# A change to a kernel

A Trainium2 kernel in raw Bass. Each change is traced through the code before it is run; then its result is given, and at the end why.

## The inputs

From the reference program:

~~~python
D_MODEL = 1024
BATCH = 1
SEQ = 1024
DEPTH = 1
MIX_WIDTH = D_MODEL
ATTN_WIDTH = MIX_WIDTH // 2
POOL_WIDTH = MIX_WIDTH - ATTN_WIDTH
HEAD_DIM = 64
N_HEADS = ATTN_WIDTH // HEAD_DIM
POOL_WINDOWS = (2, 4, 8, 16)
N_POOL_GROUPS = len(POOL_WINDOWS)
POOL_GROUP = POOL_WIDTH // N_POOL_GROUPS
D_FF = 4 * D_MODEL
PLE_DIM = 256
Q_BLOCK = 128
LN_EPS = 1e-5
RMS_EPS = 1e-6
DN_ALPHA = float((2 * DEPTH) ** 0.25)
DN_BETA = float((8 * DEPTH) ** -0.25)
PROJ_WIDTH = 3 * ATTN_WIDTH + POOL_WIDTH
_first_inputs = first_inputs
_narrow_inputs = first_inputs
CHUNK = 64
MIX_WIDTH_2 = D_MODEL
CONV_CH = MIX_WIDTH_2 // 2
CONV_WIDTH = 31
CONV_GROUPS = 8
HGRN_WIDTH = MIX_WIDTH_2 - CONV_CH
HGRN_HEADS = 4
HGRN_DK = HGRN_WIDTH // HGRN_HEADS
HGRN_DV = HGRN_WIDTH // HGRN_HEADS
IN_COLS = 2 * CONV_CH + 4 * HGRN_WIDTH
D_FF_2 = 4 * D_MODEL
GN_EPS = 1e-5
_first_inputs_2 = second_inputs
_narrow_inputs_2 = second_inputs
N_MEM = 256
EPS = 1e-6
MLSTM_HEADS = 4
QKV_BLOCK = 4
def setup_inputs(seed=0):
    out = dict(first_inputs(seed))
    for name, value in second_inputs(seed + 1).items():
        if name != "x":
            out[name + "_2"] = value
    for name, value in third_inputs(seed + 2).items():
        if name != "x":
            out[name + "_3"] = value
    return out
def setup_inputs(seed=0):
    import zlib
    import numpy as np
    out = dict(_drawn_inputs(seed))
    spreads = {}
    factors = {'g_norm_3': 2.792, 'conv_b_3': 10.27, 'g_head_3': 5.899, 'g_mem_3': 2.978}
    for name, (base, spread) in spreads.items():
        noise = np.random.default_rng([zlib.crc32(name.encode()), seed]).standard_normal(out[name].shape)
        drawn = base * np.exp(spread * noise) if base else spread * noise
        out[name] = __import__('jax').numpy.asarray(drawn.astype(out[name].dtype))
    for name, factor in factors.items():
        out[name] = (out[name] * factor).astype(out[name].dtype)
    return out
~~~

## The kernel

This version passes the check below. Parts that the changes do not touch are left out, as marked.

~~~python
import numpy as np
import concourse.bass as bass
import concourse.mybir as mybir
F32 = mybir.dt.float32
F32R = mybir.dt.float32r
ALU = mybir.AluOpType
ACT = mybir.ActivationFunctionType
AX = mybir.AxisListType
P = 128
S = 1024
D = 1024
NT = S // P
NK = D // P
HALF = 512
COLS = 512
# ... lines 16 to 29 left out
        self.sem, self.n = sem, 0
# ... lines 31 to 34 left out
class Weights:
# ... lines 36 to 39 left out
        self.issued = 0
        self.used = 0
# ... lines 42 to 46 left out
    def load(self, eng, wbuf, ap):
        n = self.issued
        if n >= 2:
            eng.wait_ge(self.mm_done, self.ends[n - 2])
        k = ap.shape[1]
        dst = wbuf[:, n % 2, 0:k, 0:ap.shape[2]] if len(ap.shape) == 3 else wbuf[:, n % 2].rearrange("p (k h) n -> p k h n", h=2)
        eng.dma_start(dst, ap).then_inc(self.loaded[n % 2], 16)
        self.issued += 1
def chunk(w, c, rows=0):
    return w[rows:rows + D, c * COLS:(c + 1) * COLS].rearrange("(k p) n -> p k n", p=P)
def pe_chunk(pe, m, lhs, rhs, n_out, wait_before=None):
    wt = m.wt
# ... lines 59 to 61 left out
    for g in range(n_out):
        G = wt.outs
# ... lines 64 to 73 left out
def pe_feature_chunk(pe, m, xT, width=S, **kw):
# ... lines 75 to 78 left out
def pe_token_chunk(pe, m, xT, tiles=NT, **kw):
# ... lines 80 to 100 left out
def pe_split_chunk(pe, m, x, x_high, w_high, at, feature, first=False, wait_before=None, halves_first=False):
    wt = m.wt
    slot = m.wbuf[:, wt.used % 2]
    for g in range(8):
        pe.wait_ge(m.split_done, at - 1 if first and g == 0 else at)
        G = wt.outs
        pe.wait_ge(wt.bank_free, G + 1)
        if wait_before:
            wait_before(g)
        for k in range(NK):
            if feature:
                tile, half = (g % 4, g // 4) if halves_first else (g // 2, g % 2)
                w = [t[:, k, tile * P:(tile + 1) * P] for t in (w_high, slot)]
                v = [high_of(t, k, half * HALF, (half + 1) * HALF) for t in (x_high, x)]
                mm = split_products(m, pe, m.bank[:, G % NBANK, :], w, v, k == 0, k == NK - 1)
            else:
                low = x(k) if callable(x) else x[:, k, :]
                v = [high_of(x_high, k, g * P, (g + 1) * P), low[:, g * P:(g + 1) * P]]
                mm = split_products(m, pe, m.bank[:, G % NBANK, :], v, [t[:, k, :] for t in (w_high, slot)], k == 0, k == NK - 1)
        mm.then_inc(wt.mm_done, 1)
        wt.outs += 1
    wt.used += 1
# ... lines 123 to 128 left out
class Norm:
    def __init__(self, m, name, eps, gain, offset, hi):
        self.m, self.eps, self.gain, self.offset, self.hi = m, eps, gain, offset, hi
        self.var_ready, self.root_ready, self.rows_ready, self.turned, self.copied, self.high, self.x_low, self.w_low_done = (
            m.sem(f"{name}_{s}") for s in ("var_ready", "root_ready", "rows_ready", "turned", "copied", "high", "x_low", "w_low"))
# ... lines 134 to 173 left out
    def tensor(self, pe, i):
        m = self.m
        pe.wait_ge(self.rows_ready, i + 1)
        for g in range(2):
# ... lines 178 to 182 left out
            t.then_inc(self.turned, 1)
# ... lines 184 to 207 left out
    def scalar_copy(self, act, i):
        m = self.m
        for k in range(NK):
            if k % 4 == 0:
                act.wait_ge(self.turned, 2 * i + k // 4 + 1)
            ins = act.activation(m.xT[:, k, i * P:(i + 1) * P], m.bank[:, 6 + k // 4, (k % 4) * P:(k % 4 + 1) * P],
                                 ACT.Identity, scale=self.gain[:, k:k + 1], bias=self.offset[:, k:k + 1])
            if k % 4 == 3:
                ins.then_inc(self.copied, 1)
# ... lines 217 to 225 left out
def pool_steps(m, pool, u, g, w, buf_a, buf_b, diff_ready):
    src, bufs, d = u[:, g, :], [buf_a, buf_b], 1
    while d < w:
# ... lines 229 to 231 left out
        pool.tensor_tensor(dst[:, d:S], src[:, d:S], src[:, 0:S - d], ALU.add).then_inc(m.pool_link.sem, 1)
# ... lines 233 to 244 left out
def add_product(dve, m, i, n, base):
    x = m.X[:, i, n * COLS:(n + 1) * COLS]
    G = base + i
    dve.wait_ge(m.wt.mm_done, G + 1)
    return dve.tensor_tensor(x, x, m.bank[:, G % NBANK, :], ALU.add)
class Modulation:
    UNITS, FIRST, BUFS = 24, 14, 7
    N = 2 * P
# ... lines 253 to 285 stand in the diff
            dve.scalar_tensor_tensor(total, w[:, k, :], self.m.c_act[:, k:k + 1], total, op0=ALU.mult,
                                     op1=ALU.add).then_inc(self.step if k < NK - 1 else self.done, 1)
# ... lines 288 to 294 stand in the diff
        m = self.m
        dve.tensor_tensor(m.mod[:, c0:c1], m.bank[:, bank, c0:c1], m.cols("b_ada", c0, c1 - c0), ALU.add).then_inc(self.taken, 1)
# ... lines 297 to 329 stand in the diff
    wt.plan([8, 8])
    base = wt.outs
    F.early, norm.lead = norm, F
    F.place(wt.used + 2, base + 16)
    x_high, w_high = m.R[1], [quarter(m.R[4], 0), m.extra[:].rearrange("p (k n) -> p k n", n=COLS)]
    n0 = wt.used
    ready, x_upper = m.sem("mix_out_1_w_split"), m.sem("mix_out_1_x_upper")
    M = m.modulation
    with nc.Block() as block:
        @block.sync
        def _(sp):
            for n in range(3, 7):
                M.load(sp, n)
            sp.wait_ge(M.done, 3)
            wt.load(sp, m.wbuf, chunk(a.w_out, 1))
            for i in range(4, NT):
                sp.dma_start(m.X[:, i, :], a.x0_spill[i]).then_inc(x_upper, 16)
            for n in range(7, M.FIRST):
                M.load(sp, n)
            wt.load(sp, m.wbuf, following[0])
# ... lines 350 to 352 left out
            wt.load(sp, m.wbuf, following[1])
            F.lead_sync(sp)
        @block.tensor
        def _(pe):
            TURN_AFTER = {0: (0,), 1: (1, 2), 2: (3, 4), 3: (5,), 4: (6,), 6: (7, 8), 7: (9,), 8: (10, 11), 9: (12, 13)}
            def products(c, before=None):
                slot = m.wbuf[:, (n0 + c) % 2]
                for g in range(NT):
                    G = wt.outs
# ... lines 362 to 379 left out
        def _(dve):
# ... lines 381 to 384 left out
            def add(i, n):
                G = base + NT * n + i
# ... lines 387 to 415 left out
            for i in range(NT):
                if i == 4:
                    dve.wait_ge(M.turned, M.FIRST)
# ... lines 419 to 431 left out
class SevenProducts:
# ... lines 433 to 441 left out
    def __init__(self, m, name, a, regions, first, scaled=False):
        self.m, self.name, self.scaled = m, name, scaled
# ... lines 444 to 450 left out
        self.stored = sems("stored_even", "stored_odd")
# ... lines 452 to 454 left out
        self.evicted, self.u_added = sems("evicted", "u_added")
# ... lines 456 to 477 left out
        self.w_high = [R4[:, r:r + 2, :].rearrange("p a (b n) -> p (a b) n", n=2 * P) for r in at]
# ... lines 479 to 482 left out
        self.total = [piece(XH, 7, 0), piece(XH, 7, 1)] + ([spare[:, 0, :], spare[:, 1, :]] if scaled else gb)
# ... lines 484 to 493 left out
        self.n0, self.base = n0, base
# ... lines 495 to 518 left out
        half, tile = g // 4, g % 4
# ... lines 520 to 560 left out
        sem, need = self.chunk_in(1 + i // 2)
# ... lines 562 to 576 left out
    def w_low(self, dve, i, parts):
        m = self.m
        for n in parts:
# ... lines 580 to 584 left out
            ins = low_part(m, dve, self.s_high[i % 2][n - 1], self.s_low[i % 2][n - 1])
# ... lines 586 to 598 left out
        for squares, tile, half in ((1, 0, 0), (2, 1, 0), (3, 2, 0), (4, 3, 0), (6, 1, 1)):
# ... lines 600 to 649 left out
        return sum(self.slice_of(k)[1] in ("P5", "P7", "P6", "P4") for k in range(n + 1))
def seven_product_feed_forward(nc, m, F, w_up, w_down, following, tail, x_spill, gain_offset=None, ahead=None):
    wt, piece, block_of = m.wt, F.piece, F.block
    n0, base = F.n0, F.base
# ... lines 654 to 661 left out
    M = m.modulation
    def stage(i):
        return F.stage[i % 2]
    def stored_after(i):
        return 16 * sum(7 if k < 12 else 4 for k in range(i % 2, i + 1, 2))
    with nc.Block() as block:
        @block.sync
        def _(sp):
            def store(sem, dst, src):
                sp.dma_start(dst, src).then_inc(sem, 16)
            def load_chunk(c):
# ... lines 673 to 676 left out
                sp.dma_start(m.wbuf[:, F.chunk_slot(c)], chunk(w_up, c)).then_inc(F.chunk_in(c)[0], 16)
            def store_pair(i, of=("C22", "C11", "C12", "C21")):
                pc, sem = stage(i), F.stored[i % 2]
                spill = [F.left_spill[t, 2 + i] for t in range(7)] if i < 12 else None
                for c in of:
# ... lines 682 to 688 left out
                    if i < 12:
                        if c == "C21":
                            for n_sum, (t, p) in enumerate(((3, 4), (4, 5), (5, 3), (6, 6))):
                                sp.wait_ge(F.h_sum, 4 * i + n_sum + 1)
                                store(sem, spill[t], pc[p])
                        store(sem, spill[{"C11": 0, "C21": 1, "C22": 2}[c]], pc[at])
                    else:
                        tile, half = {"C11": (0, 0), "C12": (0, 1), "C21": (1, 0), "C22": (1, 1)}[c]
                        store(sem, F.end_spill[2 * (i - 12) + tile][:, half * HALF:(half + 1) * HALF], pc[at])
# ... lines 698 to 706 left out
            for q in range(2):
                h, pc = F.first_h, F.first_sum
                spill = [F.left_spill[t, q] for t in range(7)]
# ... lines 710 to 729 left out
            for s in range(2):
                sp.wait_ge(F.stored[s], stored_after(12 - s))
# ... lines 732 to 750 left out
            if F.scaled:
# ... lines 752 to 755 left out
            for n in range(8, F.SLICES):
                if F.scaled and 9 <= n < 13:
                    load_row(n - 5)
                if F.scaled and n == 13:
                    load_raw(2, 0)
                if F.scaled and 14 <= n < 18:
# ... lines 762 to 772 left out
                if n == 52:
# ... lines 774 to 785 stand in the diff
                    sp.dma_start(end_h_low, F.end_spill.rearrange("t p n -> p t n")).then_inc(F.end_h_in, 16)
                load_left(n)
            wt.issued += 8
            sp.wait_ge(F.ready, F.SLICES)
            for i in [] if F.scaled else range(NT):
# ... lines 791 to 799 stand in the diff
                sp.wait_ge(tail.x_ready, i + 1)
                sp.dma_start(x_spill[i], m.X[:, i, :]).then_inc(m.half_out[i // 4], 16)
            wt.load(sp, m.wbuf, following[1])
# ... lines 803 to 870 left out
        def _(dve):
# ... lines 872 to 988 left out
                    due.setdefault(min(F.SLICES - 1, last + (4 + g if last + 7 < F.WIDE else 2 + g // 2)), []).append((Q, g))
            for n in range(2, F.SLICES):
# ... lines 991 to 998 stand in the diff
                if 37 <= n < 41:
# ... lines 1000 to 1017 left out
            dve.wait_ge(F.u_added, 12)
# ... lines 1019 to 1030 left out
        def _(act):
# ... lines 1032 to 1037 left out
            def p1(i):
                if i >= 2:
                    act.wait_ge(F.stored[i % 2], stored_after(i - 2))
# ... lines 1041 to 1105 left out
class FirstGates:
    LEAD = 3
    ORDER = [(0, 0), (0, 1), (0, 2), (0, 3), (1, 0), (0, 4), (1, 1), (0, 5),
             (1, 2), (0, 6), (1, 3), (0, 7), (1, 4), (1, 5), (1, 6), (1, 7)]
    def __init__(self, m, n0, base):
        self.m, self.n0, self.base = m, n0, base
        self.x_high, self.w_high = m.R[3], [quarter(m.R[4], h) for h in range(2)]
# ... lines 1113 to 1116 left out
    def load(self, sp, a):
        sp.dma_start(self.p_rows, a.p[0, 0].rearrange("(i p) n -> p i n", p=P)).then_inc(self.p_in, 16)
        sp.dma_start(self.w_ple, a.w_ple[0].rearrange("(k p) n -> p k n", p=P)).then_inc(self.p_in, 16)
# ... lines 1120 to 1143 left out
def per_layer_embedding(nc, m, a, G, following, V):
    wt = m.wt
    tail = Tail(m, "ln3", "layer norm", m.mod[:, 8:16], m.mod[:, 0:8], at=0)
    tail.xh, tail.junk = ([m.extra[:, (2 * n + b) * D:(2 * n + b + 1) * D] for b in range(2)] for n in range(2))
    x_high, w_high, ORDER = G.x_high, G.w_high, G.ORDER
    AHEAD = 12
    wt.plan([AHEAD, 16 - AHEAD])
    base, n0, split0 = wt.outs, wt.used, m.splits
    assert base == G.base and n0 == G.n0
    V.early = tail
    V.place(n0 + 2, base + 16, w_high[0])
    tail.split_ahead(V, V.n0, lambda i: x_high[:, :, i * P:(i + 1) * P], w_high[0])
    turned, copied, ple_done, ple_free = (m.sem(f"ple_{x}") for x in ("turned", "copied", "done", "bank_free"))
    p_in, p_rows, w_ple = G.p_in, G.p_rows, G.w_ple
    gate_ready, gated = G.gate_ready, G.gated
    gb = m.R[2][:, 0:2, :]
# ... lines 1160 to 1166 stand in the diff
            def spill(i):
                sp.wait_ge(tail.x_ready, i + 1)
                sp.dma_start(a.x_spill[i], m.X[:, i, :]).then_inc(m.spilled, 16)
            sp.wait_ge(turned, 4)
            for at, v in ((0, a.ln3_g), (1, a.ln3_b)):
                sp.dma_start(gb[:, at, :], v.partition_broadcast(P)).then_inc(gb_in, 16)
            wt.load(sp, m.wbuf, following[0])
            for i in range(6):
                spill(i)
            wt.load(sp, m.wbuf, following[1])
            for i in range(6, NT):
                spill(i)
        @block.tensor
        def _(pe):
            def turn_p():
                pe.wait_ge(p_in, 32)
                for k in range(2):
                    for half in range(2):
# ... lines 1185 to 1190 left out
                        t.then_inc(turned, 1)
            def ple(q):
                c, g = ORDER[q]
                if q >= 2:
                    pe.wait_ge(ple_free, q - 1)
                for k in range(2):
# ... lines 1197 to 1212 stand in the diff
                    pe.wait_ge(copied, 4)
                    for n in range(4):
                        ple(n)
                    pe.wait_ge(m.split_done, split0 + 1)
                if q >= 4:
                    ple(q)
                if q in TURN_BEFORE:
                    tail.turn(pe, TURN_BEFORE[q])
                G.product(pe, q)
            wt.used += 2
            wt.outs += 16
            for n in range(4):
                tail.turn(pe, 4 + n)
                V.lead_tensor(pe, n)
        @block.vector
        def _(dve):
            def take(q):
                c, i = ORDER[q]
                x = m.X[:, i, c * COLS:(c + 1) * COLS]
                dve.wait_ge(gate_ready, q + 1)
                dve.wait_ge(ple_done, q + 1)
                dve.tensor_tensor(gate[q % 4], gate[q % 4], m.bank[:, 4 + q % 2, :], ALU.mult).then_inc(ple_free, 1)
                dve.wait_ge(ple_free, q + 1)
                m.dve_link(dve, dve.tensor_tensor(x, x, gate[q % 4], ALU.add))
                dve.sem_inc(gated, 1)
            residual = m.norm_2.residual
            residual(dve, 0)
            split_weights(dve, m, n0 + 1, w_high[1])
# ... lines 1241 to 1248 stand in the diff
            def norm(i):
                tail.norm(dve, i, gb[:, 0, :], gb[:, 1, :])
            for q in range(4, 13):
                c, i = ORDER[q]
                take(q)
# ... lines 1254 to 1261 left out
            take(13)
# ... lines 1263 to 1267 left out
            take(14)
# ... lines 1269 to 1280 left out
        def _(act):
            for n in range(4):
                act.wait_ge(turned, n + 1)
# ... lines 1284 to 1307 left out
class Tail:
    LAG = 3
    splits_x = False
    def __init__(self, m, name, kind, gain, offset, gate=None, at=1):
        self.m, self.kind, self.gain, self.offset, self.gate, self.name = m, kind, gain, offset, gate, name
        self.stat_ready, self.root_ready, self.x_ready, self.x_root, self.rows_ready, self.turned, self.copied = (
            m.sem(f"{name}_{s}") for s in ("stat_ready", "root_ready", "x_ready", "x_root", "rows_ready", "turned", "copied"))
# ... lines 1315 to 1319 left out
    def split_ahead(self, lead, n, hi, w_high):
        m = self.m
        self.splits_x, self.lead, self.w_n, self.hi, self.w_high = True, lead, n, hi, w_high
        self.x_high, self.x_low, self.w_high_done, self.w_low_done = (
            m.sem(f"{self.name}_{s}") for s in ("x_high", "x_low", "w_high", "w_low"))
# ... lines 1325 to 1328 left out
    def to_high(self, dve, i):
        dve.wait_ge(self.copied, 2 * i + 2)
        high_part(self.m, dve, self.hi(i), self.tile(i)).then_inc(self.x_high, 1)
# ... lines 1332 to 1389 left out
    def rows(self, dve, i):
# ... lines 1391 to 1393 left out
        if i >= 2:
            dve.wait_ge(self.turned, 2 * i - 2)
        m.dve_link(dve, dve.reciprocal(xr[:, 2:3], xr[:, 1:2]))
        dve.tensor_scalar(self.xh[i % 2], m.X[:, i, :], xr[:, 2:3], None, ALU.mult).then_inc(self.rows_ready, 1)
    def turn(self, pe, i):
        m = self.m
        pe.wait_ge(self.rows_ready, i + 1)
        for g in range(2):
            if i >= 1:
                pe.wait_ge(self.copied, 2 * i + g - 1)
            for k in range(4):
                t = pe.transpose(m.bank[:, 6 + g, k * P:(k + 1) * P],
                                 self.xh[i % 2][:, (4 * g + k) * P:(4 * g + k + 1) * P], m.ident)
            t.then_inc(self.turned, 1)
# ... lines 1408 to 1430 left out
    def scalar_copy(self, act, i):
        m = self.m
        for k in range(NK):
            if k % 4 == 0:
                act.wait_ge(self.turned, 2 * i + k // 4 + 1)
            ins = act.activation(m.xT[:, k, i * P:(i + 1) * P], m.bank[:, 6 + k // 4, (k % 4) * P:(k % 4 + 1) * P],
                                 ACT.Identity, scale=self.gain[:, k:k + 1],
                                 bias=self.offset[:, k:k + 1] if self.offset is not None else 0.0)
            if k % 4 == 3:
                ins.then_inc(self.copied, 1)
# ... lines 1441 to 1458 left out
class FirstProjection:
# ... lines 1460 to 1462 left out
        self.n0, self.base, self.w_high = n0, base, w_high
    def product(self, pe, n):
        m, half, tile = self.m, n // 4, n % 4
        pe.wait_ge(m.wt.bank_free, self.base + n + 1)
        for k in range(NK):
            w = [t[:, k, tile * P:(tile + 1) * P] for t in (self.w_high, m.wbuf[:, self.n0 % 2])]
            v = [t[:, k, half * HALF:(half + 1) * HALF] for t in (self.x_high, m.xT)]
# ... lines 1470 to 1476 left out
class FirstValues(FirstProjection):
    def take(self, act, n):
        m, o = self.m, n % 4
        act.wait_ge(m.wt.mm_done, self.base + n + 1)
        act.activation(self.val[:, o, (n // 4) * HALF:(n // 4 + 1) * HALF], m.bank[:, (self.base + n) % NBANK, :],
                       ACT.Identity, bias=m.c("b_in_2", o)).then_inc(m.wt.bank_free, 1)
    def lead_scalar(self, act, n):
        self.take(act, n)
def project_2(nc, m, a, V, following):
    wt = m.wt
    wt.plan([8] * 6)
    base = wt.outs
    val, gate = m.R[2][:, 0:4, :], m.R[2][:, 4:8, :]
    q, fl, iv, g = m.R[3][:, 0:4, :], m.R[3][:, 4:8, :], m.i2, m.R[4][:, 4:8, :]
    irow = m.gb[:, 0, 0:HALF]
    irow_in, gated, tap = m.sem("b_i_in"), m.sem("conv_input"), m.sem("conv_tap")
# ... lines 1493 to 1505 stand in the diff
                wt.load(sp, m.wbuf, ap)
        @block.tensor
        def _(pe):
            pe.wait_ge(V.early.x_low, NT)
            for g in range(LEAD, 8):
# ... lines 1511 to 1517 stand in the diff
            for n in range(TAKEN, 8):
                V.take(act, n)
# ... lines 1520 to 1526 stand in the diff
                    act.activation(iv[:, o, :], src, ACT.Copy).then_inc(wt.bank_free, 1)
# ... lines 1528 to 1541 left out
        def _(dve):
            def split(c):
                if c == 4:
                    dve.wait_ge(wt.mm_done, base + 16)
                if c == 5:
# ... lines 1547 to 1553 stand in the diff
                dve.wait_ge(gated, k + 1)
                dve.tensor_scalar(gate[:, k, :], val[:, k, :], m.c("w_dw", (CONV_W - 1) * 4 + k), m.c("b_dw", k),
# ... lines 1556 to 1561 stand in the diff
                    dve.wait_ge(tap, n - 3)
                    y = gate[:, k, lag:S]
                    dve.scalar_tensor_tensor(y, val[:, k, 0:S - lag], m.c("w_dw", (CONV_W - 1 - lag) * 4 + k), y,
                                             op0=ALU.mult, op1=ALU.add).then_inc(tap, 1)
                    n += 1
def group_norm_and_hgrn(nc, m, a):
    wt = m.wt
# ... lines 1569 to 1571 left out
    ex = m.extra[:].rearrange("p (b s) -> p b s", s=S)
# ... lines 1573 to 1607 left out
    with nc.Block() as block:
# ... lines 1609 to 1620 left out
        def _(pe):
# ... lines 1622 to 1665 left out
            def turn(h):
                pe.wait_ge(s.ks_ready, h * NL + NL)
                if h == 0:
                    pe.wait_ge(s.gn_root, 8)
                else:
                    pe.wait_ge(s.ors_ready, 2 * h)
                for half in range(2):
                    for c in range(4):
                        t0 = (4 * half + c) * P
                        mm = pe.transpose(m.bank[:, 6 + half, c * P:(c + 1) * P], KN[:, t0:t0 + P], m.ident)
                    mm.then_inc(s.ke_turned, 1)
# ... lines 1677 to 1693 left out
            def sums(h):
# ... lines 1695 to 1720 left out
        def _(act):
# ... lines 1722 to 1744 left out
            def turned(h):
# ... lines 1746 to 1804 left out
        def _(dve):
# ... lines 1806 to 1863 left out
            def take(h, l):
                L = h * NL + l
                dve.wait_ge(s.att_done, L + 1)
                if L >= 1:
                    dve.wait_ge(s.masked, L)
                if l == 0 and h >= 1:
                    dve.wait_ge(s.av_done, h)
                dve.copy_predicated(att.rearrange("p (c t) -> p c t", t=P), where[:, l:l + 1, :].broadcast_to([P, NT, P]),
                                    m.bank[:, 2 * (L % 2):2 * (L % 2) + 2, :].rearrange("p b (c t) -> p (b c) t", t=P))\
                    .then_inc(s.masked, 1)
# ... lines 1874 to 1931 left out
def mix_out_2(nc, m, a, following, F):
    wt = m.wt
    tail = Tail(m, "post_mix", "gated rms", m.mod[:, 32:40], m.mod[:, 24:32], gate=m.gb[:, 0, :], at=0)
    x_high, w_high = m.R[1], [m.extra[:].rearrange("p (k n) -> p k n", n=COLS), quarter(m.R[4], 1)]
    wt.plan([8, 8])
    base, split0 = wt.outs, m.splits
    F.early = tail
    F.place(wt.used + 2, base + 16)
    tail.split_ahead(F, wt.used + 2, lambda i: m.R[2][:, :, i * P:(i + 1) * P], F.first_w_high)
    with nc.Block() as block:
# ... lines 1942 to 1956 left out
        def _(dve):
# ... lines 1958 to 1963 left out
            for n in range(2):
                for i in range(NT):
                    G = base + 8 * n + i
# ... lines 1967 to 1975 left out
N_MEM = 256
# ... lines 1977 to 1982 left out
class FirstQueries(FirstProjection):
# ... lines 1984 to 1986 left out
    def take(self, act, n):
        m = self.m
        act.wait_ge(m.wt.mm_done, self.base + n + 1)
        act.activation(self.dest(m, n), m.bank[:, (self.base + n) % NBANK, :], ACT.Copy,
                       scale=A_DIM ** -0.5 if n < 8 else 1.0).then_inc(m.wt.bank_free, 1)
# ... lines 1992 to 1997 left out
def project_attention(nc, m, a, Q, following):
    wt = m.wt
    wt.plan([8] * 4)
    base = wt.outs
# ... lines 2002 to 2006 left out
    tables_in, swapped, turned = m.sem("rope_tables_in"), m.sem("rope_swapped"), m.sem("rope_turned")
    spare = m.extra[:].rearrange("p (k n) -> p k n", n=COLS)
    w_high = [None, quarter(m.R[3], 0), quarter(m.R[3], 1), quarter(m.R[4], 0)]
    n0, split0 = wt.used, m.splits
    LEAD, TAKEN = 4, 3
    with nc.Block() as block:
# ... lines 2013 to 2057 left out
        def _(dve):
            def turn(u):
                h = slice((u // 4 % 2) * HALF, (u // 4 % 2 + 1) * HALF)
                dve.wait_ge(swapped, u + 1)
                dve.tensor_tensor(tmp[u % 2], m.bank[:, 4 + u % 2, :], sin[:, h], ALU.mult).then_inc(m.dve_link.sem, 1)
                m.dve_link.n += 1
                m.dve_link(dve, dve.tensor_tensor(part(u), part(u), cos[:, h], ALU.mult))
                dve.tensor_tensor(part(u), part(u), tmp[u % 2], ALU.add).then_inc(turned, 1)
# ... lines 2066 to 2077 left out
def dilated_attention(nc, m, a, chunks, following):
    wt = m.wt
# ... lines 2080 to 2083 left out
    SB, PT = [T[:, 1, :], T[:, 2, :]], [T[:, 3, :], T[:, 4, :]]
    stage = [T[:, 5, 0:HALF], T[:, 5, HALF:S]]
    F = Names()
    F.n0, F.base, F.split0 = wt.used, wt.outs, m.splits
# ... lines 2088 to 2093 left out
    F.feature = [f for _, f in chunks]
# ... lines 2095 to 2097 left out
    F.high = [[spare[:, j, :] for j in range(NK)], rest]
# ... lines 2099 to 2101 left out
    N = len(units)
    tab, s_done, max_ready, exp_ready, scaled, turned, copied, o_done, y_ready = (
        m.sem(f"da_{x}") for x in ("table_in", "scores", "max", "exp", "scaled", "turned", "copied", "out_done", "out"))
    F.w_high_ready, F.w_split, staged, m.stage_out = (
        m.sem("da_w_high_ready"), m.sem("da_w_split"), m.sem("da_staged"), [m.sem(f"da_stage_out_{b}") for b in range(2)])
    halves = lambda t: 1 if t < 4 else 2
    turns = [sum(halves(t) for _, t in units[:n + 1]) for n in range(N)]
    st = m.da_stat
    with nc.Block() as block:
# ... lines 2111 to 2126 left out
        def _(pe):
# ... lines 2128 to 2140 left out
            def turn(n, g):
                h, t = units[n]
                if g == 0:
                    pe.wait_ge(scaled, n + 1)
                    if n >= 1:
                        pe.wait_ge(copied, turns[n - 1])
                else:
                    pe.wait_ge(copied, turns[n] - 1)
                for j in range(4 * g, min(t + 1, 4 * g + 4)):
                    mm = pe.transpose(m.bank[:, TURN_BANK, (j % 4) * P:(j % 4 + 1) * P],
                                      SB[n % 2][:, j * P:(j + 1) * P], m.ident)
                mm.then_inc(turned, 1)
# ... lines 2153 to 2181 left out
        def _(act):
# ... lines 2183 to 2190 left out
            for n in range(N + 2):
# ... lines 2192 to 2198 left out
                if n < NG:
# ... lines 2200 to 2204 left out
                    else:
                        if n >= GATE:
                            ins = act.activation(stage[n % 2], m.bank[:, 6 + n % 2, :], ACT.Tanh, scale=0.5)
                        else:
                            ins = act.activation(stage[n % 2], m.bank[:, 6 + n % 2, :], ACT.Copy)
# ... lines 2210 to 2277 left out
def cross_attention(nc, m, a, following):
    wt = m.wt
    wt.plan([4, MEM_T, 8])
    base = wt.outs
    qx, y, yd = m.R[2][:, 0:4, :], m.R[2][:, 4:8, :], m.R[3][:, 4:8, :]
    y_high = m.R[1]
    w_high = [m.extra[:].rearrange("p (k n) -> p k n", n=COLS), quarter(m.R[3], 0)]
# ... lines 2285 to 2289 left out
    SB, PT = [T[:, 6, :], T[:, 7, :]], [T[:, 0, :], T[:, 1, :]]
    xs = m.xa_stat
    rows, turned, copied, s_done, max_ready, exp_ready, p_ready, w_turned, w_copied, o_done = (
        m.sem(f"xa_{x}") for x in ("rows", "turned", "copied", "scores", "max", "exp",
                                   "weights", "w_turned", "w_copied", "out_done"))
# ... lines 2295 to 2298 left out
    n0 = wt.used
# ... lines 2300 to 2304 left out
    with nc.Block() as block:
# ... lines 2306 to 2331 left out
        def _(pe):
# ... lines 2333 to 2343 left out
            def mem_values(i):
                G = wt.outs
# ... lines 2346 to 2353 left out
            def product(g):
                G = wt.outs
# ... lines 2356 to 2378 left out
            def turn(t):
                pe.wait_ge(p_ready, t + 1)
                for g in range(2):
                    if t:
                        pe.wait_ge(w_copied, 2 * (t - 1) + g + 1)
                    for j in range(4):
                        mm = pe.transpose(m.bank[:, 4 + g, j * P:(j + 1) * P],
                                          SB[t % 2][:, (4 * g + j) * P:(4 * g + j + 1) * P], m.ident)
                    mm.then_inc(w_turned, 1)
# ... lines 2388 to 2413 left out
        def _(act):
# ... lines 2415 to 2425 left out
            for n in range(4):
                G = base + n
# ... lines 2428 to 2509 left out
    wt = m.wt
    wt.plan([8])
    base = wt.outs
# ... lines 2513 to 2518 left out
    rows, rows2 = m.gb[:, 0, :], m.gb[:, 1, :]
# ... lines 2520 to 2534 left out
    s.v_ready, s.gates_done, s.spilled = (
        m.sem("ml_v_ready"), m.sem("ml_gates_done"), [m.sem(f"ml_spilled_{b}") for b in range(2)])
    s.sx_ready = m.sem("ml_sx_ready")
    w_high = quarter(m.R[3], 0)
    n0, split0 = wt.used, m.splits
# ... lines 2540 to 2760 left out
def mlstm(nc, m, a, following):
    wt = m.wt
    wt.plan([8] * 2)
    base = wt.outs
    n0, split0 = wt.used, m.splits
# ... lines 2766 to 2770 left out
    w_high = [v[:, :, 0:COLS], m.extra[:].rearrange("p (k n) -> p k n", n=COLS)]
# ... lines 2772 to 2807 left out
    s.y_high, s.y_split, s.w_high, s.w_split = (
        m.sem("mx_y_high"), m.sem("mx_y_split"), m.sem("mx_w_high"), m.sem("mx_w_split"))
    s.x_ready, s.x_root, s.final, s.g_final_in = (
        m.sem("mo_x_ready"), m.sem("mo_x_root"), m.sem("mo_final"), m.sem("mo_g_final_in"))
    stored = [m.sem(f"stored_{b}") for b in range(2)]
    units = [(j, h) for j in range(NT) for h in range(M_HEADS)]
    N = len(units)
# ... lines 2815 to 2831 left out
    with nc.Block() as block:
# ... lines 2833 to 2860 left out
        def _(pe):
# ... lines 2862 to 2873 left out
            def turns(n):
                j, h = units[n]
                if n >= 2 and n - 2 < NU:
                    pe.wait_ge(s.kg_ready, n - 1)
                elif n >= 2:
                    pe.wait_ge(s.kg_ready, NU)
                if n - 2 >= TURN:
                    pe.wait_ge(s.headed, n - 1 - TURN)
                if n >= TURN:
                    turn_h(n - TURN)
                if n < NU:
                    for c in range(2):
                        mm = pe.transpose(m.bank[:, n % 2, c * P:(c + 1) * P],
                                          k[:, 2 * h + c, j * P:(j + 1) * P], m.ident)
                    mm.then_inc(s.k_turned, 1)
# ... lines 2889 to 2934 left out
            def products(c, g):
                G = wt.outs
# ... lines 2937 to 2957 left out
        def _(act):
# ... lines 2959 to 2986 left out
            def head(u):
                j, h = units[u]
                act.wait_ge(s.h_turned, u + 1)
                for c in range(2):
                    ins = act.activation(y[:, 2 * h + c, j * P:(j + 1) * P], turn_place(u, c), ACT.Copy,
# ... lines 2992 to 3033 left out
        def _(dve):
# ... lines 3035 to 3102 left out
            def close(j):
                dve.wait_ge(s.skipped, j + 1)
                dve.wait_ge(s.z_in[j % 2], 32 * (j // 2 + 1))
                for n in range(2):
                    part = tile(y, j)[:, 4 * n:4 * n + 4, :]
                    ins = dve.scalar_tensor_tensor(part, part, 0.5, z_of(j, n), op0=ALU.mult, op1=ALU.mult)
# ... lines 3109 to 3175 left out
    wt = m.wt
# ... lines 3177 to 3194 left out
        mm = split_products(m, pe, m.bank[:, 6 + n % 2, :], w, v, k == 0, k == NK - 1)
    mm.then_inc(wt.mm_done, 1)
def embed_attention_1(nc, m, a, following):
    wt = m.wt
# ... lines 3199 to 3201 left out
    rows = m.R[2][:, 0, 0:3 * P].rearrange("p (a n) -> p a n", n=P)
# ... lines 3203 to 3262 left out
    rows_in, rows_turned, x_out = m.sem("b1_rows_in"), m.sem("b1_rows_turned"), m.sem("b1_x_out")
# ... lines 3264 to 3268 left out
    s.weights, s.turned, s.copied, s.av_done = (m.sem(f"a1_{x}") for x in ("weights", "turned", "copied", "values_done"))
    s.ones, s.scanned = m.sem("a1_ones"), m.sem("a1_scanned")
# ... lines 3271 to 3277 left out
    M = m.modulation
    with nc.Block() as block:
# ... lines 3280 to 3316 left out
        def _(pe):
# ... lines 3318 to 3368 left out
            def turn(i):
                n, c, gi, t, odd, w, at, top = where(i)
                pe.wait_ge(s.weights, i + 1)
                if i >= 2:
                    pe.wait_ge(s.copied, i - 1)
                for j in range(w // P):
                    mm = pe.transpose(m.bank[:, 4 + i % 2, j * P:(j + 1) * P], hit[n % 3][:, at + j * P:at + (j + 1) * P], m.ident)
                mm.then_inc(s.turned, 1)
# ... lines 3377 to 3389 left out
            def sums(gi):
# ... lines 3391 to 3434 left out
        def _(act):
# ... lines 3436 to 3477 left out
            def take(gi):
                pair, half = groups[gi]
                act.wait_ge(s.av_done, last_part[gi] + 1)
                if gi >= 1:
                    act.wait_ge(s.mixed, gi)
                act.activation(sq, m.bank[:, 6 + gi % 2, :], ACT.Square).then_inc(s.sq_ready, 1)
                act.activation(mixT[:, pair, half * HALF:(half + 1) * HALF], m.bank[:, 6 + gi % 2, :], ACT.Copy).then_inc(s.out_taken, 1)
# ... lines 3485 to 3689 left out
    half = ROPE_DIM // 2
# ... lines 3691 to 3713 left out
def build(nc, a):
    with nc.allow_non_contiguous_dma(reason="weight chunks"):
        def sem(name):
            return nc.alloc_semaphore(name)
# ... lines 3718 to 3720 left out
        m.sem, m.pe = sem, nc.tensor
        m.wt = Weights(nc, sem)
# ... lines 3723 to 3729 left out
        m.R = [sb_split(f"region{r}", NK, S) for r in range(5)]
        m.wbuf = sb_split("weight_chunks", 2, NK, COLS)
        m.gb = sb_split("gain_offset", 2, D)
        m.cst = sb_split("constants", 7, P)
        m.extra = sb_split("extra", 4 * S)
        m.ident, m.ones, m.cap, m.headmean = (m.cst[:, t, :] for t in (0, 1, 5, 6))
# ... lines 3736 to 3739 left out
        m.bank = nc.alloc_psum_tensor("banks", [P, 8, HALF], F32)
# ... lines 3741 to 3747 left out
        m.c_act, m.mod, m.xroot, m.lbt = sb("silu_c", 8)[:], sb("modulation", 48)[:], sb("x_root", 2, 3)[:], sb("lower_bound", 12)[:]
# ... lines 3749 to 3763 left out
        m.mask4, m.blk, m.wgate = sb("mask4", 32)[:], sb("blocks", 3, NK, 4)[:], sb("w_gate", 24, 8)[:]
        m.chunk_gain, m.chunk_decay = (m.poolfix[:, 2 * b:2 * b + 2, :].rearrange("p a n -> p (a n)") for b in range(2))
# ... lines 3766 to 3772 stand in the diff
        m.half_out = [m.spilled, sem("x_upper_half_out")]
        m.mix_out = [sem(f"x_after_mix_out_{b}") for b in range(2)]
        a.left_spill = nc.dram_tensor("left_spill", (7, 14, P, HALF), F32, kind="Internal").ap()
        a.end_spill = nc.dram_tensor("end_spill", (4, P, S), F32, kind="Internal").ap()
        a.x_spill = nc.dram_tensor("x_spill", (NT, P, D), F32, kind="Internal").ap()
        m.cols = lambda name, k, n: m.col[:, where[name] + k:where[name] + k + n]
        stages(nc, m, a)
def name_regions(m):
    m.X, m.xT, m.Y = m.R[0], m.R[1], m.R[3]
# ... lines 3782 to 3784 left out
    m.R[a], m.R[b] = m.R[b], m.R[a]
    name_regions(m)
def stages(nc, m, a):
    own = nc.snapshot_sems()
    m.mix_high, m.mix_split, m.wout_split = m.sem("b1_mix_high"), m.sem("b1_mix_split"), m.sem("b1_w_out_split")
    m.x_again, m.modulation = m.sem("b1_x_again"), Modulation(m, a)
    first = nc.snapshot_sems()
    embed_attention_1(nc, m, a, [chunk(a.w_out, 0)])
# ... lines 3793 to 3795 left out
    mix_out_1(nc, m, a, [chunk(a.w_up, c) for c in range(2)], ff_1)
# ... lines 3797 to 3803 left out
    values.x_high, values.val = m.R[3], m.R[2][:, 0:4, :]
# ... lines 3805 to 3816 left out
    queries.early, queries.x_high = tail_2, m.R[2]
# ... lines 3818 to 3837 left out
    a.ln3_b, a.c_2, a.w_ada_2 = t["ln3_b"][0], t["c_2"][0], t["w_ada_2"][0]
    a.b_ada_2, a.g_pre_mix_2, a.w_in_2 = t["b_ada_2"][0], t["g_pre_mix_2"][0], t["w_in_2"][0]
# ... lines 3840 to 3884 left out
~~~

## The check

Each version is built for the chip and then run in the instruction-level simulator with its race detector on. The run must end, and the outputs must be finite and agree with the reference within bounds. A version can fail by a data race, a semaphore race, a deadlock, NaN or inf, wrong values, a read of memory that it has not written, or a refusal by the build. The simulator fills memory that was never written with NaN and refuses most reads of bytes that still belong to an earlier tile.

## Change 1, to the kernel above

~~~diff
--- before.py
+++ after.py
@@ -253,33 +253,30 @@
     def __init__(self, m, a):
         self.m = m
         self.w = a.w_ada_2.rearrange("(k p) (c n) -> c p k n", p=P, n=self.N)
-        self.w_half = a.w_ada_2.rearrange("(h k p) (c n) -> c h p k n", h=2, p=P, n=self.N)
         slot_0, r3 = m.wbuf[:, 0].rearrange("p k n -> p (k n)"), m.R[3][:].rearrange("p k n -> p (k n)")
         at = [(m.extra[:], 0), (slot_0, 0), (slot_0, 1)] + [(r3, b) for b in range(4)]
         self.buf = [t[:, b * 2 * S:(b + 1) * 2 * S].rearrange("p (k n) -> p k n", n=self.N) for t, b in at]
         self.sums = m.gb[:].rearrange("p a (b n) -> p (a b) n", n=self.N)
-        self.half_buf = [m.extra[:, (2 + b) * S:(3 + b) * S].rearrange("p (k n) -> p k n", n=self.N) for b in range(2)]
-        self.half_sum = m.cst[:, 2:6, :].rearrange("p (a b) n -> p a (b n)", b=2)
         self.loaded = [m.sem(f"modulation_in_{b}") for b in range(self.BUFS)]
         self.step, self.done, self.turned, self.taken = (m.sem(f"modulation_{x}") for x in ("step", "done", "turned", "taken"))
-        self.half_in = [m.sem(f"modulation_half_in_{b}") for b in range(2)]
-        self.half_step, self.half_done, self.half_out, self.rows_in = (
-            m.sem(f"modulation_{x}") for x in ("half_step", "half_done", "half_out", "rows_in"))
-        self.spill = a.mod_spill
-        self.rows = m.extra[:, 0:(self.UNITS - self.FIRST) * self.N].rearrange("p (j n) -> p j n", n=self.N)
     def buf_of(self, n):
         return n if n < 7 else 3 + (n - 3) % 4
     def uses(self, n):
-        return 1 if n < 7 else 1 + (n - 3) // 4
+        return sum(self.buf_of(k) == self.buf_of(n) for k in range(n + 1))
+    def again(self):
+        r3 = self.m.R[3][:].rearrange("p k n -> p (k n)")
+        self.buf[3:] = [r3[:, b * 2 * S:(b + 1) * 2 * S].rearrange("p (k n) -> p k n", n=self.N) for b in range(4)]
+    def sum_of(self, n):
+        return self.sums[:, n % 8 if n < self.FIRST else 4 + n % 4, :]
     def load(self, sp, n):
         if n >= 7:
             sp.wait_ge(self.done, n - 3)
         sp.dma_start(self.buf[self.buf_of(n)], self.w[n]).then_inc(self.loaded[self.buf_of(n)], 16)
     def unit(self, dve, n):
-        w, total = self.buf[self.buf_of(n)], self.sums[:, n % 8, :]
+        w, total = self.buf[self.buf_of(n)], self.sum_of(n)
         dve.wait_ge(self.loaded[self.buf_of(n)], 16 * self.uses(n))
         if n >= 8:
-            dve.wait_ge(self.turned, n - 7)
+            dve.wait_ge(self.turned, n - 7 if n < self.FIRST else n - 3)
         dve.tensor_scalar(total, w[:, 0, :], self.m.c_act[:, 0:1], None, ALU.mult).then_inc(self.step, 1)
         for k in range(1, NK):
             dve.wait_ge(self.step, 7 * n + k)
@@ -288,7 +285,7 @@
     def turn(self, pe, n):
         pe.wait_ge(self.done, n + 1)
         for t in range(2):
-            mm = pe.matmul(self.m.bank[:, 5, 2 * n + t:2 * n + t + 1], self.sums[:, n % 8, t * P:(t + 1) * P],
+            mm = pe.matmul(self.m.bank[:, 5, 2 * n + t:2 * n + t + 1], self.sum_of(n)[:, t * P:(t + 1) * P],
                            self.m.ones[:, 0:1], start=True, stop=True, skip_group_check=True)
         mm.then_inc(self.turned, 1)
     def take(self, dve, bank, c0, c1, at, gain, n):
@@ -297,33 +294,6 @@
         dve.wait_ge(self.taken, n + 1)
         part = m.mod[:, at:at + 8]
         m.dve_link(dve, dve.scalar_tensor_tensor(part, part, 1.0, m.cols(gain, 0, 8), op0=ALU.add, op1=ALU.mult))
-    def load_half(self, sp, n):
-        if n >= 2:
-            sp.wait_ge(self.half_done, n - 1)
-        sp.dma_start(self.half_buf[n % 2], self.w_half[self.FIRST + n // 2, n % 2]).then_inc(self.half_in[n % 2], 16)
-    def half(self, dve, n):
-        u, h = n // 2, n % 2
-        w, total = self.half_buf[h], self.half_sum[:, u % 2, :]
-        dve.wait_ge(self.half_in[h], 16 * (u + 1))
-        if h == 0 and u >= 2:
-            dve.wait_ge(self.half_out, 16 * (u - 1))
-        for k in range(4):
-            c = self.m.c_act[:, 4 * h + k:4 * h + k + 1]
-            if k:
-                dve.wait_ge(self.half_step, 3 * n + k)
-            elif h:
-                dve.wait_ge(self.half_done, n)
-            if h == 0 and k == 0:
-                ins = dve.tensor_scalar(total, w[:, 0, :], c, None, ALU.mult)
-            else:
-                ins = dve.scalar_tensor_tensor(total, w[:, k, :], c, total, op0=ALU.mult, op1=ALU.add)
-            ins.then_inc(self.half_step if k < 3 else self.half_done, 1)
-    def store(self, sp, u):
-        sp.wait_ge(self.half_done, 2 * u + 2)
-        sp.dma_start(self.spill[u], self.half_sum[:, u % 2, :]).then_inc(self.half_out, 16)
-    def load_rows(self, sp):
-        sp.wait_ge(self.half_out, 16 * (self.UNITS - self.FIRST))
-        sp.dma_start(self.rows, self.spill.rearrange("j p n -> p j n")).then_inc(self.rows_in, 16)
 def mix_out_1(nc, m, a, following, F):
     wt = m.wt
     norm = Norm(m, "ln1", LN_EPS, m.cols("ln1_g", 0, 8), m.cols("ln1_b", 0, 8), lambda i: m.R[3][:, :, i * P:(i + 1) * P])
@@ -774,12 +744,6 @@
                     sp.wait_ge(F.ready, 49)
                     load_raw(2, 1)
                     load_raw(3, 1)
-                if F.scaled and 41 <= n < 81 and n % 2:
-                    if n == 41:
-                        sp.wait_ge(F.stored[1], stored_after(13))
-                    M.load_half(sp, (n - 41) // 2)
-                if F.scaled and 48 <= n <= 84 and n % 4 == 0:
-                    M.store(sp, (n - 48) // 4)
                 if n == 84:
                     sp.wait_ge(F.stored[1], stored_after(13))
                     sp.wait_ge(F.slice_done, 80)
@@ -791,9 +755,6 @@
                 if i == NT - 1:
                     sp.wait_ge(F.u_added, 12)
                 sp.dma_start(m.X[:, i, :], x_spill[i]).then_inc(x_back[i], 16)
-            if F.scaled:
-                sp.wait_ge(F.u_added, 12)
-                M.load_rows(sp)
             tail.sync(sp)
             wt.load(sp, m.wbuf, following[0])
             for i in [] if F.scaled else range(NT):
@@ -991,8 +952,6 @@
                 prepare(n)
                 if F.scaled and n in RESIDUAL_AT:
                     residual(RESIDUAL_AT.index(n))
-                if F.scaled and 44 <= n < 84 and n % 2 == 0:
-                    M.half(dve, (n - 44) // 2)
                 for Q, g in due.get(n, []):
                     if Q < 13:
                         evict(Q, g)
@@ -1160,7 +1119,6 @@
     p_T = m.R[2][:, 2:4, :]
     gate = G.gate
     gb_in = m.sem("ple_gain_offset_in")
-    M, mod_done = m.modulation, m.sem("ple_mod_done")
     with nc.Block() as block:
         @block.sync
         def _(sp):
@@ -1197,16 +1155,8 @@
                     mm = pe.matmul(m.bank[:, 4 + q % 2, :], p_T[:, k, g * P:(g + 1) * P],
                                    w_ple[:, k, c * COLS:(c + 1) * COLS], start=(k == 0), stop=(k == 1))
                 mm.then_inc(ple_done, 1)
-            def modulation():
-                pe.wait_ge(M.rows_in, 16)
-                for c in range(2 * M.FIRST, 2 * M.UNITS):
-                    j = c - 2 * M.FIRST
-                    mm = pe.matmul(m.bank[:, 7, c:c + 1], M.rows[:, j // 2, j % 2 * P:(j % 2 + 1) * P], m.ones[:, 0:1],
-                                   start=True, stop=True, skip_group_check=True)
-                mm.then_inc(mod_done, 1)
             TURN_BEFORE = {8: 0, 10: 1, 12: 2, 14: 3}
             pe.wait_ge(G.early.x_low, NT)
-            modulation()
             for q in range(G.LEAD, 16):
                 if q == 4:
                     turn_p()
@@ -1241,8 +1191,6 @@
             m.splits += 1
             for i in range(1, 5):
                 residual(dve, i)
-            dve.wait_ge(mod_done, 1)
-            M.take(dve, 7, 2 * M.FIRST, 2 * M.UNITS, 32, "g_pre_ffn", 1)
             for q in range(4):
                 take(q)
             dve.wait_ge(gb_in, 32)
@@ -1493,13 +1441,21 @@
     spare = m.extra[:].rearrange("p (k n) -> p k n", n=COLS)
     x_high, w_high = m.X, [None, quarter(m.R[4], 1), spare, quarter(m.R[4], 0), quarter(m.R[4], 1), spare]
     n0, split0 = wt.used, m.splits
-    assert base == V.base and n0 == V.n0
+    assert base == V.base and n0 == V.n0 and wt.issued - wt.used == 2
     LEAD, TAKEN = 4, 3
+    M = m.modulation
+    M.again()
     with nc.Block() as block:
         @block.sync
         def _(sp):
             sp.dma_start(irow, a.b_in_2[4 * HALF:5 * HALF].partition_broadcast(P)).then_inc(irow_in, 16)
-            for c in range(wt.issued - wt.used, 6):
+            sp.wait_ge(m.spilled, 16 * NT)
+            for n in range(14, 17):
+                M.load(sp, n)
+            wt.load(sp, m.wbuf, chunk(a.w_in_2, 2))
+            for n in range(17, M.UNITS):
+                M.load(sp, n)
+            for c in range(3, 6):
                 wt.load(sp, m.wbuf, chunk(a.w_in_2, c))
             sp.wait_ge(wt.mm_done, base + 48)
             for ap in following:
@@ -1511,7 +1467,13 @@
                 V.product(pe, g)
             wt.used += 1
             wt.outs += 8
-            for c in range(1, 6):
+            TURN_BEFORE = {0: (14, 15), 1: (16,), 2: (17,), 3: (18,), 5: (19, 20), 6: (21,), 7: (22,)}
+            def turns(g):
+                for n in TURN_BEFORE.get(g, ()):
+                    M.turn(pe, n)
+            pe_split_chunk(pe, m, m.xT, x_high, w_high[1], split0 + 1, True, wait_before=turns)
+            M.turn(pe, 23)
+            for c in range(2, 6):
                 pe_split_chunk(pe, m, m.xT, x_high, w_high[c], split0 + c, c != 4)
         @block.scalar
         def _(act):
@@ -1520,7 +1482,7 @@
             for n in range(8, 48):
                 c, o = n // 8, n % 8
                 if n == 16:
-                    act.wait_ge(m.spilled, 16 * NT)
+                    act.wait_ge(M.done, M.UNITS)
                 act.wait_ge(wt.mm_done, base + n + 1)
                 src = m.bank[:, (base + n) % NBANK, :]
                 if c == 4:
@@ -1547,7 +1509,11 @@
                     dve.wait_ge(wt.mm_done, base + 24)
                 split_weights(dve, m, n0 + c, w_high[c])
             split(1)
+            for n in range(14, 18):
+                M.unit(dve, n)
             split(2)
+            for n in range(18, M.UNITS):
+                M.unit(dve, n)
             m.splits += 5
             n = 0
             for k in range(4):
@@ -1556,6 +1522,9 @@
                                   ALU.mult, ALU.add).then_inc(tap, 1)
                 n += 1
             for lag in range(1, CONV_W):
+                if lag == 2:
+                    dve.wait_ge(M.turned, M.UNITS)
+                    M.take(dve, 5, 2 * M.FIRST, 2 * M.UNITS, 32, "g_pre_ffn", 1)
                 if lag in (2, 12, 20):
                     split({2: 3, 12: 4, 20: 5}[lag])
                 for k in range(4):
@@ -3766,7 +3735,6 @@
         m.bgate, m.a_cols, m.em_cols, m.den = sb("b_gate", 1)[:], sb("a_columns", 32)[:], sb("exp_m_columns", 32)[:], sb("den", 2)[:]
         a.f_spill = nc.dram_tensor("f_spill", (64, P, HALF), F32, kind="Internal").ap()
         a.x0_spill = nc.dram_tensor("x0_spill", (NT, P, D), F32, kind="Internal").ap()
-        a.mod_spill = nc.dram_tensor("modulation_parts", (Modulation.UNITS - Modulation.FIRST, P, Modulation.N), F32, kind="Internal").ap()
         a.sx_spill = nc.dram_tensor("sx_spill", (NK, P, S), F32, kind="Internal").ap()
         m.split_done, m.splits = sem("split_done"), 0
         m.spilled, m.x_back = sem("x_spilled"), sem("x_back")
~~~

### Trace

1. The hunks, in order.
- `Modulation.__init__`: drops `w_half`, `half_buf`, `half_sum`, the half semaphores, `spill` and `rows`.
- `uses` becomes a count. New `again` rebinds `buf[3:]` to the current `m.R[3]`; new `sum_of` picks slots of `m.gb`.
- `unit` and `turn` use `sum_of`; `unit` waits `n - 3` on `turned` from unit 14.
- The half-unit methods `load_half`, `half`, `store`, `load_rows` go.
- Feed-forward: SP loses the half loads, the stores, and the `u_added` wait with `load_rows`; DVE loses `M.half`.
- `per_layer_embedding`: PE loses `modulation()` (bank 7); DVE loses `mod_done` and the take.
- `project_2`: SP loads units 14–23; PE turns 14–22 in chunk 1 and 23 after it (bank 5); DVE runs the units and the take; ACT waits `M.done` instead of `m.spilled`.
- `build`: the DRAM spill tensor goes.

2. `uses`. Buffers 3..6 take n = 3..6, then 7..10, and so on. n=14: `3+(11%4)` = 6, shared with 6, 10 and 14, count 3; the old formula gives 1+11//4 = 3. n=23: `3+(20%4)` = 3, with 3, 7, 11, 15, 19, 23, count 6; old 1+20//4 = 6. Each load adds 16, so the loaded waits agree.

3. Loads. `sp.wait_ge(self.done, n - 3)`: n=14 wants 11 and n=17 wants 14, both met once units 0–13 are done. n=18 reuses buffer 6 and wants 15, that is unit 14 finished. n=23 wants 20, unit 19, which had buffer 3. No buffer is overwritten early.

4. Sums. `4 + n % 4` gives 14→6, 15→7, 16→4, 17→5, 18→6, 23→7. Each slot is 256 columns of the 2048 in `m.gb`, so slots 4–7 are `gb[:,1,:]`, while `irow` is `gb[:,0,0:HALF]`, slots 0–1. They are disjoint. Unit 18 reuses slot 6 after `turned` ≥ 15, exactly the turn of 14. Unit 23 waits 20, the turn of 19 (slot 7). The step wait `7*n+k` starts at 99, one past the 98 of fourteen units of seven increments, so it continues correctly.

5. Can PE, DVE and SP lock each other? SP loads 14, 15, 16, then chunk 2, which waits `ends[n-2]`. With `wt.issued - wt.used == 2` that is the end of chunk 0, `base+8`, and chunk 0 needs no unit. DVE does split(1), then 14..17; load 17 follows chunk 2. PE chunk 1 turns 14 and 15 before g=0, 16 before 1, 17 before 2, 18 before 3. Unit 18 follows split(2), which needs only chunk 2 loaded. Unit 19 wants turned 16 (the turn of 15, g=0); 20 wants 17 (g=1); 21 wants 18 (g=2); 22 wants 19 (g=3); 23 wants 20 (turn of 19, g=5). Turns 19 and 20 sit at g=5, 21 at 6, 22 at 7, 23 after the chunk. Every wait points backward.

6. ACT at n=16 waits `M.done` 24. That needs only chunk 1's turns, and chunk 1's banks are freed by ACT at n below 16. Chunk 2's bank frees come after it, and no unit waits on chunk 2. No cycle.

7. Bank 5. Elsewhere ring products run beside separate work in banks 4 to 7, and `mix_out_1` turned its units into bank 5 beside its products; the value of `NBANK` is left out. The latest earlier bank 5 reads are DVE's `take` in `per_layer_embedding`, which precede the units on DVE, and PE waits `done` before writing. The Trainium skill's PSUM page says two engines on one bank and quadrant collide; here the DVE read waits `M.turned, M.UNITS`, so it closes. `start=True` clears bits only; each column is one complete matmul, so columns 28..47 keep their data.

8. `take(dve, 5, 28, 48, 32, "g_pre_ffn", 1)`: 20 columns are written, then `mod[32:40]` is scaled. `taken` ≥ 2 matches the removed call's index 1. The first printed use of these columns afterwards is `mix_out_2`, later. The removed call came before project_2 and nothing printed between reads columns 28 up.

9. Operands: DVE reads SBUF fp32 and writes `gb`; PE's moving operand is `ones[:, 0:1]`, as before. Legal.

10. R[3]. `x_high = m.X` here and the old ACT wait on `m.spilled` show that R[3] now holds the old residual. ACT writes `q` and `fl` in R[3] only after `M.done` 24, which follows the loads and hence `m.spilled`; each unit's step chain covers its earlier reads. So the dropped ACT wait is covered transitively.

11. Is `m.spilled` enough for the DMA itself? Unit 14 lands in flat columns 6144..8191, the old X tiles 6 and 7. The spill of tile 7 waits `x_ready` 8, but `rows` afterwards reads `m.X[:, i, :]` on DVE into `xh`, and SP has no printed wait on `rows_ready`. If one block can run on while another engine is still in the former block, this is an unordered write against that read. The end of `with nc.Block()` separates the stages: `rows(7)` must be issued in the former block, since PE's `tail.turn(pe, 7)` there waits on it. Whether the block's exit joins the engines is not shown, and the Trainium skill does not say. Two facts favour a join: V's leading products are deliberately pulled into the earlier block, with ACT taking only three of four there, and `irow` is loaded with no wait. This stays the open risk.

12. Removed waits in the feed-forward. `u_added` ≥ 12 stood before `load_rows` into `extra`; with scaling, `F.total` has two pieces in `spare`, which explains it. `wt.load` afterwards has its own `ends` wait. The `stored[1]` wait at n=41 guarded `half_buf`; the one at n=84 remains. The bodies of `load_left` and `tail.sync` are left out, and no printed access depends on the removed waits.

13. Modulation semaphores: the earlier version still used `taken` in `per_layer_embedding`, and `V.early.x_low` is carried over into project_2, so a clear in between looks unlikely, though the lines are left out.

14. Forecast: counts, slots and waits agree throughout and no deadlock appears. The riskiest new access is the load of unit 14 over old X tiles 6–7; `sp.wait_ge(m.spilled, 16 * NT)` closes it against the spill, and the block boundary is expected to close it against `rows(7)`. A pass is expected, with a data race there as the main alternative.

Verdict before the run: it passes the check (chance of passing: 68 in 100).

### Result

The version passed the check. It also gave the right result on a Trainium2 chip.

## Why change 1 passed

A near version deadlocked:

~~~text
DeadlockException: Deadlock detected!
simulate(): machine quiescent with 43 timeline(s) still parked — deadlock:
  core 0 I-12346: parked on SemWait { wait: SyncWait { sync_type: semaphore, id: 102, ant_name: Some("mm_done"), wait_mode: sem_ge_imm, wait_value: Some(112), wait_reg: None }, receive_overhead_ns: 0 }
  core 0 I-12645: parked on SemWait { wait: SyncWait { sync_type: semaphore, id: 126, ant_name: Some("modulation_done"), wait_mode: sem_ge_imm, wait_value: Some(22), wait_reg: None }, receive_overhead_ns: 29 }
~~~

From that version to this one:

~~~diff
--- before.py
+++ after.py
@@ -1454,10 +1454,7 @@
                 M.load(sp, n)
             wt.load(sp, m.wbuf, chunk(a.w_in_2, 2))
-            for n in range(17, 21):
+            for n in range(17, M.UNITS):
                 M.load(sp, n)
-            wt.load(sp, m.wbuf, chunk(a.w_in_2, 3))
-            for n in range(21, M.UNITS):
-                M.load(sp, n)
-            for c in range(4, 6):
+            for c in range(3, 6):
                 wt.load(sp, m.wbuf, chunk(a.w_in_2, c))
             sp.wait_ge(wt.mm_done, base + 48)
~~~

The place where the version could most easily have broken is the order of loads on SP in `project_2`. In `Weights.load` the rule is `eng.wait_ge(self.mm_done, self.ends[n - 2])`, so loading chunk 3 waits for the end of chunk 1, `mm_done` at `base + 16`. Inside chunk 1 PE turns units 14 to 22, with 21 before g = 6, and `turn` waits `self.done` at `n + 1`. So every unit needed in chunk 1 must be loaded before SP reaches chunk 3.

`for n in range(17, M.UNITS):` ahead of `for c in range(3, 6):` keeps that order. The load of chunk 2 may stand earlier, because it waits only for chunk 0.

The near version loaded chunk 3 after unit 20. Its message fits: a wait for `mm_done` 112, which is `base + 16` if `base` is 96, likely SP's; and `modulation_done` 22, the value that `turn` of unit 21 waits for, likely PE's. Unit 21 could not be loaded until chunk 1 ended, and chunk 1 could not end without unit 21. The message does not name the engines. The rule comes from the code, and the message bears it out.

The trace in hindsight. The forecast was right. Step 5 decided it: its unit and turn counts hold, and it places chunk 2 correctly against chunk 0. Step 5's "Every wait points backward" leaves out the closest wait: chunk 3's load needs `base + 16`, and it is safe only because the loads of units 14 to 22, which chunk 1 turns before its last product, precede it; unit 23 is turned after the chunk.

Steps 7, 12 and 13 rested on left-out lines (`NBANK`, the feed-forward bodies, the clearing of semaphores). Step 11's block boundary was a guess; the simulator's pass shows no race with `rows(7)` there, and the chip's right result is one run that gives no order. The trace names that boundary as the riskiest access, not the order of the loads.

To carry over. When loads for a second stream are put into a queue that also carries double-buffered weight chunks, check each chunk load's wait against the chunk whose products consume the second stream: every load those products need must be issued before any chunk load that waits for the end of that chunk or of a later one.
